# A change to a kernel

A Trainium2 kernel in raw Bass. Each change is traced through the code before it is run; then its result is given, and at the end why.

## The inputs

From the reference program:

~~~python
D_MODEL = 1024
BATCH = 1
SEQ = 1024
DEPTH = 2
GRID_W = 64
CTX_LEN = 256
N_MIXERS = 2
D_INNER = D_MODEL
HEAD_DIM = 64
N_HEADS = D_INNER // HEAD_DIM
N_FGROUPS = 8
FGROUP_DIM = D_INNER // N_FGROUPS
LORA_DECAY = 64
LORA_ICLR = 64
LORA_VRES = 32
N_DIR = 2
N_TSHIFT = 6
N_FOURIER = (DEPTH + 1) // 2
N_RWKV = DEPTH // 2
RMS_EPS = 1e-6
GN_EPS = 64e-5
kernel_name = "fnet_rwkv7_sandwich_adaln_prefix_trunk"
_drawn_inputs = setup_inputs
def setup_inputs(seed: int = 0) -> dict:
    key = jax.random.key(seed)
    ks = iter(jax.random.split(key, 40))
    nrm = lambda shape, s: jax.random.normal(next(ks), shape, jnp.float32) * s
    nv = max(N_RWKV - 1, 0)
    return {
        "x": nrm((BATCH, SEQ, D_MODEL), 1.0),
        "c": nrm((BATCH, D_MODEL), 1.0),
        "ctx": nrm((BATCH, CTX_LEN, D_MODEL), 1.0),
        "c_ctx": nrm((D_MODEL,), 1.0),
        "mod_w": nrm((DEPTH, D_MODEL, 3 * D_MODEL), D_MODEL ** -0.5),
        "mod_b": nrm((DEPTH, 3 * D_MODEL), 0.02),
        "norm_pre": 1.0 + nrm((DEPTH, D_MODEL), 0.05),
        "norm_post": 1.0 + nrm((DEPTH, D_MODEL), 0.05),
        "f_w_in": nrm((N_FOURIER, D_MODEL, 2 * D_INNER), D_MODEL ** -0.5),
        "f_w_mix": nrm((N_FOURIER, N_FGROUPS, FGROUP_DIM, FGROUP_DIM), FGROUP_DIM ** -0.5),
        "f_b_mix": nrm((N_FOURIER, D_INNER), 0.02),
        "f_w_out": nrm((N_FOURIER, D_INNER, D_MODEL), D_INNER ** -0.5),
        "r_mu": jax.random.uniform(next(ks), (N_RWKV, N_TSHIFT, D_MODEL), jnp.float32),
        "r_w_in": nrm((N_RWKV, 4, D_MODEL, D_INNER), D_MODEL ** -0.5),
        "r_w0": jax.random.uniform(next(ks), (N_RWKV, N_DIR, D_INNER), jnp.float32, minval=-3.0, maxval=0.5),
        "r_w1": nrm((N_RWKV, N_DIR, D_MODEL, LORA_DECAY), D_MODEL ** -0.5),
        "r_w2": nrm((N_RWKV, N_DIR, LORA_DECAY, D_INNER), 0.5 * LORA_DECAY ** -0.5),
        "r_a0": nrm((N_RWKV, N_DIR, D_INNER), 0.5),
        "r_a1": nrm((N_RWKV, N_DIR, D_MODEL, LORA_ICLR), D_MODEL ** -0.5),
        "r_a2": nrm((N_RWKV, N_DIR, LORA_ICLR, D_INNER), LORA_ICLR ** -0.5),
        "r_v0": nrm((nv, D_INNER), 0.5),
        "r_v1": nrm((nv, D_MODEL, LORA_VRES), D_MODEL ** -0.5),
        "r_v2": nrm((nv, LORA_VRES, D_INNER), LORA_VRES ** -0.5),
        "r_k_k": 1.0 + nrm((N_RWKV, D_INNER), 0.1),
        "r_k_a": 1.0 + nrm((N_RWKV, D_INNER), 0.1),
        "r_r_k": nrm((N_RWKV, N_HEADS, HEAD_DIM), 0.1),
        "r_ln_w": 1.0 + nrm((N_RWKV, D_INNER), 0.05),
        "r_ln_b": nrm((N_RWKV, D_INNER), 0.01),
        "r_w_out": nrm((N_RWKV, D_INNER, D_MODEL), D_INNER ** -0.5),
    }
def setup_inputs(seed=0):
    import zlib
    import numpy as np
    out = dict(_drawn_inputs(seed))
    spreads = {}
    factors = {'f_b_mix': 3.676, 'r_ln_w': 2.852, 'r_ln_b': 40.768}
    for name, (base, spread) in spreads.items():
        noise = np.random.default_rng([zlib.crc32(name.encode()), seed]).standard_normal(out[name].shape)
        drawn = base * np.exp(spread * noise) if base else spread * noise
        out[name] = __import__('jax').numpy.asarray(drawn.astype(out[name].dtype))
    for name, factor in factors.items():
        out[name] = (out[name] * factor).astype(out[name].dtype)
    return out
~~~

## The kernel

This version passes the check below. Parts that the changes do not touch are left out, as marked.

~~~python
from contextlib import ExitStack
import numpy as np
import concourse.bass as bass
from concourse import mybir
F32 = mybir.dt.float32
I32 = mybir.dt.int32
ALU = mybir.AluOpType
ACT = mybir.ActivationFunctionType
P = 128
D = 1024
KT = D // P
CTX = 256
LAT = 1024
T = CTX + LAT
HD = 64
# ... lines 16 to 18 left out
NCH = T // CH
FG = P
HALF = LAT // 2
BLK = [(0, 512), (512, 512), (1024, 256)]
RMS_EPS = 1e-6
GN_EPS = 64e-5
DECAY = float(np.exp(-0.5))
VEC = {}
for _n, _k in (("c", 1), ("c_ctx", 1), ("mod_b0", 3), ("mod_b1", 3), ("norm_pre", 2), ("norm_post", 2),
               ("f_b_mix", 1), ("mu", 6), ("w0", 2), ("a0", 2), ("k_k", 1), ("k_a", 1), ("r_k", 1),
               ("ln_w", 1), ("ln_b", 1)):
    VEC[_n] = sum(v[1] for v in VEC.values()) if VEC else 0
    VEC[_n] = (VEC[_n], _k * KT)
NVEC = sum(v[1] for v in VEC.values())
FEATS = ("kd0", "b0", "sw0", "negkk", "kd1", "b1", "sw1", "r")
NF = len(FEATS)
def lat(a):
    return slice(CTX + a, CTX + LAT)
# ... lines 37 to 44 stand in the diff
        sa_d = dram("iclr_scratch", [KT, P, NDIR, T])
        ks_d = dram("ksum_scratch", [KT, P, LAT])
        bv_d = dram("bonus_scratch", [KT, P, LAT])
        gz_d = dram("gate_scratch", [KT, P, LAT])
        fe_d = dram("feature_scratch", [KT * NCH, P, NF, CH])
# ... lines 50 to 55 left out
        ps = es.enter_context(nc.psum_tensor("ps", [P, 8, 512], F32))
        vec = es.enter_context(nc.sbuf_tensor("vec", [P, NVEC], F32))
        mod = es.enter_context(nc.sbuf_tensor("mod", [P, 2, 24, 2], F32))
        pre_s = es.enter_context(nc.sbuf_tensor("pre_s", [P, 2, KT, 2], F32))
        post_s = es.enter_context(nc.sbuf_tensor("post_s", [P, 2, KT, 2], F32))
        ones = es.enter_context(nc.sbuf_tensor("ones", [P, P], F32))
        hones = es.enter_context(nc.sbuf_tensor("hones", [P, P], F32))
        ident = es.enter_context(nc.sbuf_tensor("ident", [P, P], F32))
# ... lines 64 to 174 stand in the diff
                for k in range(KT):
                    if k >= 2:
                        v.wait_ge(h_ready, 2 * (k - 1))
                    v.tensor_tensor(xn[:, k % 2, :], src(k), rstd[:], ALU.mult).then_inc(xn_ready, 1)
            else:
                for k in range(KT):
                    act.wait_ge(xn_ready, k + 1)
                    for c, seg in ((1, slice(0, CTX)), (0, slice(CTX, T))):
                        act.activation(h[:, k, seg], xn[:, k % 2, seg], ACT.Identity,
                                       scale=pre_s[:, layer, k, c:c + 1], bias=mod[:, layer, k, c:c + 1]).then_inc(h_ready, 1)
        l0 = es.enter_context(ExitStack())
# ... lines 186 to 215 stand in the diff
            wi = sb("fw_slab", [P, 2, KT, P])
            ctab = sb("ctab", [P, 2, P])
            wmx = sb("wmix", [P, KT, P])
            cw = sb("cw", [P, KT, 2 * P])
            tl = sb("time_tab_lat", [P, KT, 2, HALF])
            alt = sb("alt", [P, 2])
            tc = sb("time_tab_ctx", [P, 2, 2, CTX])
            ub = sb("u_group", [P, T])
            zb = sb("z_group", [P, 1, T])
            ab = sb("ab_group", [P, NCH, 2 * P])
            qs = sb("q_part", [P, HALF])
            fb = sb("f_group", [P, T])
            tab_in, w_in_u, w_in_z = sem("tab_in"), sem("w_in_u"), sem("w_in_z")
            cwp, cwr = sem("cw_products"), sem("cw_ready")
            u_mm, z_mm, ab_mm, f_mm = sem("u_mm"), sem("z_mm"), sem("ab_mm"), sem("f_mm")
# ... lines 231 to 246 stand in the diff
                        sp.wait_ge(z_mm, g * 3)
                        sp.dma_start(wi[:, 1], A["fwin"][g + KT]).then_inc(w_in_z, 16)
# ... lines 249 to 261 stand in the diff
                            if half == 0:
                                pe.wait_ge(ab_out, g * 5)
                            else:
                                pe.wait_ge(f_out, g * 4)
                            for b, (a, n) in enumerate(BLK):
                                for k in range(KT):
                                    mm = pe.matmul(ps[:, b0 + b, 0:n], wi[:, half, k, :], h0[:, k, a:a + n], start=k == 0, stop=k == KT - 1)
                                mm.then_inc(done, 1)
# ... lines 270 to 281 left out
                        for t in range(KT):
                            mm = pe.matmul(ps[:, 5, CTX:CTX + 2], ab[:, 2 + t, 0:P], alt[:], start=t == 0, stop=t == KT - 1)
                        for c in range(2):
                            for t in range(2):
                                mm = pe.matmul(ps[:, 5, 0:CTX], ab[:, t, c * P:c * P + P], tc[:, t, c, :],
                                               start=c + t == 0, stop=c + t == 2)
# ... lines 288 to 297 stand in the diff
                            if b == 0:
                                act.wait_ge(ab_mm, g * 5)
                            act.activation(ub[:, a:a + n], ps[:, b, 0:n], ACT.Copy).then_inc(u_out, 1)
                        for b, (a, n) in enumerate(BLK):
                            act.wait_ge(z_mm, g * 3 + (b + 1))
                            if b == 0:
                                act.wait_ge(fg_out, g)
                            act.activation(zsig[:, a:a + n], ps[:, 3 + b, 0:n], ACT.Sigmoid).then_inc(zs_out, 1)
                        act.wait_ge(f_mm, g * 3 + 2)
                        act.activation(qs[:], ps[:, 4, :], ACT.Copy).then_inc(q_out, 1)
                @block.vector
                def _(v):
                    with v.Fori(0, KT) as g:
                        for b, (a, n) in enumerate(BLK):
                            v.wait_ge(zs_out, g * 3 + (b + 1))
                            v.tensor_tensor(zb[:, 0, a:a + n], zsig[:, a:a + n], ps[:, 3 + b, 0:n], ALU.mult).then_inc(z_out, 1)
                        for q in range(NCH // 2):
                            v.wait_ge(ab_mm, g * 5 + (q + 1))
                            v.tensor_copy(ab[:, 2 * q:2 * q + 2, :], ps[:, (6 + q) % 8, :].rearrange("p (t e) -> p t e", t=2)).then_inc(ab_out, 1)
                        v.wait_ge(f_mm, g * 3 + 3)
                        v.tensor_copy(fb[:, 0:CTX], ps[:, 5, 0:CTX]).then_inc(f_out, 1)
                        v.tensor_copy(fb[:, CTX + HALF:CTX + HALF + 1], ps[:, 5, CTX:CTX + 1]).then_inc(f_out, 1)
                        v.wait_ge(q_out, g + 1)
                        v.tensor_tensor(fb[:, CTX:CTX + HALF], ps[:, 3, :], qs[:], ALU.subtract).then_inc(f_out, 1)
                        v.tensor_tensor(fb[:, CTX + HALF + 1:T][:, ::-1], ps[:, 3, 1:HALF], qs[:, 1:HALF], ALU.add).then_inc(f_out, 1)
                        v.wait_ge(f_out, g * 4 + 4)
                        v.scalar_tensor_tensor(fgo[:, g, :], fb[:], vec[:, bass.ds(g + VEC["f_b_mix"][0], 1)], zb[:, 0, :],
                                               ALU.add, ALU.mult).then_inc(fg_out, 1)
        def out_proj(ph, tag, wts, src, dst, ntok):
            blks = [(a, min(512, ntok - a)) for a in range(0, ntok, 512)]
# ... lines 328 to 331 left out
            with nc.Block() as block:
                @block.sync
                def _(sp):
                    for s in range(2):
                        sp.dma_start(w[:, s], wts[s]).then_inc(w_in[s], 16)
                    with sp.Fori(1, KT // 2) as i:
                        for s in range(2):
                            sp.wait_ge(mm_done, i * (2 * nb) + (s - 1) * nb)
                            sp.dma_start(w[:, s], wts[i * 2 + s]).then_inc(w_in[s], 16)
# ... lines 341 to 354 left out
                def _(act):
                    with act.Fori(0, KT // 2) as i:
                        for s in range(2):
                            for b, (a, n) in enumerate(blks):
                                act.wait_ge(mm_done, i * (2 * nb) + (s * nb + b + 1))
                                act.activation(dst[:, i * 2 + s, a:a + n], ps[:, b, 0:n], ACT.Copy).then_inc(out_done, 1)
        with ExitStack() as ph:
            out_proj(ph, "l0", A["fwout"], fgo, h0, T)
# ... lines 363 to 378 stand in the diff
                            v.wait_ge(x_ready, 2 * (k - 1))
                        v.tensor_tensor(on[:, k % 2, :], h0[:, k, :], rstd[:], ALU.mult).then_inc(on_ready, 1)
                        v.wait_ge(on_ready, k + 1)
# ... lines 382 to 387 stand in the diff
            rstd, rr, f_act, f_pe, f_dve = rms_stats(ph, "pre1", lambda k: xt[:, k, :], T)
            with nc.Block() as block:
                @block.sync
                def _(sp):
                    sp.dma_start(x1_d, xt[:, :, CTX:T]).then_inc(spill, 16)
                    sp.wait_ge(spill, 16)
                @block.scalar
                def _(act):
                    f_act(act, lambda e, k: None)
                    pre_norm(None, act, 1, None, None, None, xn, xn_ready, h0, h_ready)
                @block.tensor
                def _(pe):
                    f_pe(pe)
                @block.vector
# ... lines 402 to 407 stand in the diff
            sc_, sd = sem("shift_chain"), sem("shift_done")
            pc_ = sem("shift_pool")
            with nc.Block() as block:
                @block.vector
                def _(v):
                    n = [0]
                    def link(ins):
                        n[0] += 1
                        ins.then_inc(sc_, 1)
                        v.wait_ge(sc_, n[0])
# ... lines 418 to 434 left out
        def mix(ph, tag, m, lo):
            done = sem(f"mixed_{tag}")
# ... lines 437 to 450 left out
                    def _(sp):
                        sp.dma_start(w1[:], A["w1" if m == 0 else "a1"]).then_inc(w_in, 16)
                    @block.vector
                    def _(v):
                        f_mix(v)
                    @block.tensor
                    def _(pe):
                        pe.wait_ge(w_in, 16)
                        for k in range(KT):
                            pe.wait_ge(mixed, k + 1)
                            for b, (a, n) in enumerate(BLK):
                                mm = pe.matmul(ps[:, b, 0:n], w1[:, k, :], xt[:, k, a:a + n], start=k == 0, stop=k == KT - 1)
                        mm.then_inc(mm_done, 1)
                    @block.scalar
                    def _(act):
                        act.wait_ge(mm_done, 1)
                        for b, (a, n) in enumerate(BLK):
                            act.activation(hid[:, m, a:a + n], ps[:, b, 0:n], ACT.Tanh if m == 0 else ACT.Copy).then_inc(out_done, 1)
        with ExitStack() as ph:
            w2 = ph.enter_context(nc.sbuf_tensor("lora_up", [P, 2, 2, NDIR, P], F32))
            sw = ph.enter_context(nc.sbuf_tensor("sw_out", [P, 2, NDIR, T], F32))
            sa = ph.enter_context(nc.sbuf_tensor("sa_out", [P, 2, NDIR, T], F32))
            w_in, st = [sem(f"l2_in{u}") for u in range(2)], [sem(f"l2_stored{u}") for u in range(2)]
            up_mm, up_out, zeroed = sem("l2_mm"), sem("l2_out"), sem("l2_zeroed")
            with nc.Block() as block:
# ... lines 476 to 499 left out
                def _(v):
                    v.memset(w2[:], 0.0).then_inc(zeroed, 1)
                @block.tensor
                def _(pe):
                    with pe.Fori(0, KT - 1, 2) as j:
                        for u in range(2):
                            pe.wait_ge(w_in[u], j * 16 + 32)
                            for q in range(4):
                                m, d = q // 2, q % 2
                                pe.wait_ge(up_out, (j + u) * 12 + (0, 0, 3, 6)[q])
                                for b, (a, n) in enumerate(BLK):
                                    mm = pe.matmul(ps[:, 3 * d + b, 0:n], w2[:, u, m, d, :], hid[:, m, a:a + n], start=True, stop=True)
                                mm.then_inc(up_mm, 1)
                @block.scalar
                def _(act):
                    with act.Fori(0, KT - 1, 2) as j:
                        for u in range(2):
                            act.wait_ge(st[u], j * 24)
                            for q in range(4):
                                m, d = q // 2, q % 2
                                act.wait_ge(up_mm, (j + u) * 4 + (q + 1))
                                for b, (a, n) in enumerate(BLK):
                                    act.activation((sw, sa)[m][:, u, d, a:a + n], ps[:, 3 * d + b, 0:n], ACT.Sigmoid,
                                                   bias=vec[:, bass.ds(j + (u + VEC[("w0", "a0")[m]][0] + d * KT), 1)]).then_inc(up_out, 1)
        lo_.close()
        LB = [(CTX, 512), (CTX + 512, 512)]
        with ExitStack() as ph:
            def sb(name, shape):
                return ph.enter_context(nc.sbuf_tensor(name, shape, F32))
# ... lines 529 to 531 left out
            kn, sq = sb("k_nat", [P, 2, T]), sb("kk_sq", [P, 2, T])
# ... lines 533 to 537 left out
            rk, bv, ks, vn = fo[:, 0, 0, 0:LAT], fo[:, 0, 1, 0:LAT], kn[:, 0, 0:LAT], [sa[:, u, 0:LAT] for u in range(2)]
            go, gs = [sq[:, u, 0:LAT] for u in range(2)], [am[:, u, 0:LAT] for u in range(2)]
            w_in = [sem(f"w_in{u}") for u in range(2)]
            mixed, sa_in, k_mm, k_out, n_mm, root, am_ready, kk_steps, kd_steps, kd_st, kk_st = (sem(n) for n in (
# ... lines 542 to 551 left out
            with nc.Block() as block:
# ... lines 553 to 800 left out
                def _(v):
# ... lines 802 to 852 left out
                    def bonus_out(j, u):
                        v.wait_ge(b_mm, j + 1)
                        v.wait_ge(b_st, j * 16)
                        v.tensor_tensor(pair(bv), ps[:, 3:5, :], pair(vn[u]), ALU.mult).then_inc(b_out, 1)
                    def rk_tile(j, u):
                        v.wait_ge(r_out, j * 2 + 2)
                        v.wait_ge(kv_in, j * 32 + 32)
                        v.scalar_tensor_tensor(rk, ro[u][:, 0, CTX:T], vec[:, bass.ds(j + VEC["r_k"][0], 1)], ks, ALU.mult, ALU.mult).then_inc(rkc, 1)
# ... lines 861 to 870 left out
                    def g_tile(j, u, first=False):
                        for b in range(2):
# ... lines 873 to 875 left out
                            v.tensor_tensor(go[u][:, b * 512:(b + 1) * 512], gs[u][:, b * 512:(b + 1) * 512], ps[:, b, :], ALU.mult).then_inc(g_out, 1)
                    v.wait_ge(v_st[0], KT // 2 * 32)
                    for u in range(2):
                        g_tile(u, u, True)
                    with v.Fori(2, KT - 1, 2) as j:
# ... lines 881 to 887 stand in the diff
            def sb(name, shape):
                return ph.enter_context(nc.sbuf_tensor(name, shape, F32))
            yi, bi, gi = sb("y_in", [P, NDIR, LAT]), sb("bonus_in", [P, LAT]), sb("gate_in", [P, LAT])
            y, yc, sq, sd_ = (sb(n, [P, LAT]) for n in ("y", "y_centred", "y_sq", "y_std"))
            y_in, bg_in, chain, m_mm, sqr, v_mm, root = (sem("y_in"), sem("bg_in"), sem("y_chain"), sem("mean_mm"), sem("y_sq_ready"),
                                                        sem("var_mm"), sem("y_root"))
            NL = 9
            b2 = lambda t: t[:].rearrange("p (b t) -> p b t", b=2)
            with nc.Block() as block:
                @block.sync
                def _(sp):
                    with sp.Fori(0, KT) as j:
                        sp.wait_ge(chain, j * NL)
                        for d in range(NDIR):
                            sp.dma_start(yi[:, d].rearrange("p (c t) -> p c t", t=CH), y_v[j, :, d, 2:NCH]).then_inc(y_in, 16)
                        sp.dma_start(bi[:], bv_d[j]).then_inc(bg_in, 16)
                        sp.dma_start(gi[:], gz_d[j]).then_inc(bg_in, 16)
                @block.tensor
                def _(pe):
                    with pe.Fori(0, KT) as j:
                        pe.wait_ge(chain, j * NL + 1)
                        for b in range(2):
                            mm = pe.matmul(ps[:, b, :], hones[:], y[:, b * 512:(b + 1) * 512], start=True, stop=True)
                        mm.then_inc(m_mm, 1)
                        pe.wait_ge(sqr, j + 1)
                        for b in range(2):
                            mm = pe.matmul(ps[:, 2 + b, :], hones[:], sq[:, b * 512:(b + 1) * 512], start=True, stop=True)
                        mm.then_inc(v_mm, 1)
                @block.scalar
                def _(act):
                    with act.Fori(0, KT) as j:
                        act.wait_ge(chain, j * NL + 2)
                        act.activation(sq[:], yc[:], ACT.Square).then_inc(sqr, 1)
                        act.wait_ge(v_mm, j + 1)
                        act.activation(b2(sd_), ps[:, 2:4, :], ACT.Sqrt, scale=1.0 / HD, bias=eps[:, 1:2]).then_inc(root, 1)
                @block.vector
                def _(v):
                    with v.Fori(0, KT) as j:
                        n = [0]
                        def link(ins):
                            n[0] += 1
                            ins.then_inc(chain, 1)
                            v.wait_ge(chain, j * NL + n[0])
# ... lines 931 to 945 left out
        ol = fin.enter_context(nc.sbuf_tensor("o_last", [P, KT, LAT], F32))
        with ExitStack() as ph:
            out_proj(ph, "l1", A["rwout"], gl, ol, LAT)
        with ExitStack() as ph:
            rstd, rr, f_act, f_pe, f_dve = rms_stats(ph, "post1", lambda k: ol[:, k, :], LAT)
            x1 = ph.enter_context(nc.sbuf_tensor("x1", [P, KT, LAT], F32))
            x_in, on_ready, o_ready, st = sem("x1_in"), sem("on1_ready"), sem("out_ready"), sem("out_stored")
            with nc.Block() as block:
                @block.sync
                def _(sp):
                    sp.dma_start(x1[:], x1_d).then_inc(x_in, 16)
                    for k in range(KT):
                        sp.wait_ge(o_ready, k + 1)
                        sp.dma_start(A["out"][k], x1[:, k, :]).then_inc(st, 16)
                    sp.wait_ge(st, KT * 16)
                @block.scalar
                def _(act):
                    f_act(act, lambda e, k: None)
                @block.tensor
                def _(pe):
                    f_pe(pe)
                @block.vector
                def _(v):
                    f_dve(v)
                    v.wait_ge(x_in, 16)
                    for k in range(KT):
                        v.tensor_tensor(ol[:, k, :], ol[:, k, :], rstd[:], ALU.mult).then_inc(on_ready, 1)
                        v.wait_ge(on_ready, k + 1)
                        v.scalar_tensor_tensor(x1[:, k, :], ol[:, k, :], post_s[:, 1, k, 0:1], x1[:, k, :],
                                               ALU.mult, ALU.add).then_inc(o_ready, 1)
# ... lines 976 to 996 left out
def scan(nc, es, sem, ps, A, fe_d, v_d, y_d):
    ph = es.enter_context(ExitStack())
    def sb(name, shape, dt=F32):
        return ph.enter_context(nc.sbuf_tensor(name, shape, dt))
# ... lines 1001 to 1005 left out
    ident, strict, incl, restart = tab[:, 0:64], tab[:, 64:192], tab[:, 192:448], tab[:, 448:576]
# ... lines 1007 to 1020 left out
    tab_in, msk = sem("scan_tab_in"), sem("mask_ready")
    ld_f, ld_v, y_st = [sem(f"feat_in{s}") for s in two], [sem(f"v_in{l}") for l in range(SETS)], [sem(f"y_stored{s}") for s in two]
    cum_ready, exp_ready, op_ready, sp_ready = sem("cum_ready"), sem("exp_ready"), sem("operands_ready"), sem("sp_ready")
    pa, pb, pr, psa, pst, py = (sem(n) for n in ("pe_first", "pe_second", "pe_r", "pe_sa", "pe_state", "pe_y"))
    aa, ab, ard, asa, ay = (sem(n) for n in ("act_first", "act_second", "act_r", "act_sa", "act_y"))
# ... lines 1026 to 1435 left out
def kernel(x, c, ctx, c_ctx, mod_w, mod_b, norm_pre, norm_post, f_w_in, f_w_mix, f_b_mix, f_w_out,
# ... lines 1437 to 1443 left out
    vec = np.ascontiguousarray(np.concatenate([cols(a) for a in (
# ... lines 1445 to 1447 left out
    ctab = np.stack([np.cos(cg), np.sin(cg)], axis=1) / np.sqrt(P)
# ... lines 1449 to 1460 left out
    smask = np.stack([np.repeat(m, 2, axis=1).reshape(P, 256) for m in tab_levels], axis=1)
    strict, incl = dirs(s < t, s > t), dirs(s <= t, s >= t)
    restart = np.tile(np.arange(P) % CK != 0, (P, 1))
    stab = np.concatenate([s == t, strict.reshape(P, 128), np.tile(incl.reshape(P, 128), (1, 2)), restart], axis=1)
    up = lambda w: n(w).reshape(NDIR * LORA, KT, P).transpose(1, 0, 2)
    down = lambda w: np.ascontiguousarray(n(w).reshape(NDIR, KT, P, LORA).transpose(2, 1, 0, 3).reshape(P, KT, P))
# ... lines 1467 to 1473 stand in the diff
        "stab": f(stab), "smask": f(smask),
        "ctab": f(ctab), "tlat": f(tlat), "alt": f(alt), "tctx": f(tctx),
        "w1": down(n(r_w1)[0]), "a1": down(n(r_a1)[0]),
        "w2a2": np.ascontiguousarray(np.stack([up(n(r_w2)[0]), up(n(r_a2)[0])], axis=2)),
    }
    nc = bacc.Bacc("TRN2", target_bir_lowering=False, num_devices=1)
    A = {k: nc.dram_tensor(f"in_{k}", a.shape, F32, kind="ExternalInput").ap() for k, a in arrays.items()}
    A["out"] = nc.dram_tensor("out", [KT, P, LAT], F32, kind="ExternalOutput").ap()
# ... lines 1482 to 1484 left out
~~~

## The check

Each version is built for the chip and then run in the instruction-level simulator with its race detector on. The run must end, and the outputs must be finite and agree with the reference within bounds. A version can fail by a data race, a semaphore race, a deadlock, NaN or inf, wrong values, a read of memory that it has not written, or a refusal by the build. The simulator fills memory that was never written with NaN and refuses most reads of bytes that still belong to an earlier tile.

## Change 1, to the kernel above

~~~diff
--- before.py
+++ after.py
@@ -37,8 +37,15 @@
 def build(nc, A):
     es = ExitStack()
     with es:
+        held = []
         def sem(name):
-            return es.enter_context(nc.semaphore(name))
+            held.append(nc.alloc_semaphore(name=name))
+            return held[-1]
+        def free_semaphores():
+            nc.all_engine_barrier()
+            nc.clear_and_free_semaphores(held)
+            nc.all_engine_barrier()
+            held.clear()
         def dram(name, shape):
             return nc.dram_tensor(name, shape, F32, kind="Internal").ap()
         x1_d = dram("x1_scratch", [P, KT, LAT])
@@ -64,111 +71,51 @@
         eps = es.enter_context(nc.sbuf_tensor("eps", [P, 4], F32))
         kam = es.enter_context(nc.sbuf_tensor("kam", [P, KT], F32))
         nkk = es.enter_context(nc.sbuf_tensor("nkk", [P, KT], F32))
-        const_ready = sem("const_ready")
+        cond = es.enter_context(nc.sbuf_tensor("cond", [P, KT, 2], F32))
+        sig = es.enter_context(nc.sbuf_tensor("cond_sig", [P, 2 * KT], F32))
         def vcol(name, i, n=1):
             return vec[:, bass.ds(VEC[name][0] + i, n)]
-        with ExitStack() as ph:
-            wm = ph.enter_context(nc.sbuf_tensor("mod_slab", [P, 4, KT, P], F32))
-            cond = ph.enter_context(nc.sbuf_tensor("cond", [P, KT, 2], F32))
-            sig = ph.enter_context(nc.sbuf_tensor("cond_sig", [P, 2 * KT], F32))
-            vec_in, slab_in = sem("vec_in"), [sem(f"mod_slab_in{i}") for i in range(4)]
-            cond_ready, mod_mm, mod_out, cst, vchain = sem("cond_ready"), sem("mod_mm"), sem("mod_out"), sem("cst"), sem("mod_chain")
-            cond_sig = sem("cond_sig_ready")
-            NS = 48
-            with nc.Block() as block:
-                @block.sync
-                def _(sp):
-                    sp.dma_start(vec[:], A["vec"]).then_inc(vec_in, 16)
-                    for s in range(4):
-                        sp.dma_start(wm[:, s], A["modw"][s]).then_inc(slab_in[s], 16)
-                    with sp.Fori(1, NS // 4) as i:
-                        for s in range(4):
-                            sp.wait_ge(mod_mm, i * 4 + (s - 3))
-                            sp.dma_start(wm[:, s], A["modw"][i * 4 + s]).then_inc(slab_in[s], 16)
-                @block.gpsimd
-                def _(g):
-                    g.memset(ones[:], 1.0).then_inc(cst, 1)
-                    g.memset(ident[:], 0.0).then_inc(cst, 1)
-                    g.memset(hones[:], 0.0).then_inc(cst, 1)
-                    g.memset(eps[:, 0:1], RMS_EPS).then_inc(cst, 1)
-                    g.memset(eps[:, 1:2], GN_EPS).then_inc(cst, 1)
-                    g.wait_ge(cst, 5)
-                    g.affine_select(out=ident[:], in_=ident[:], compare_op=ALU.not_equal, fill=1.0, base=0,
-                                    pattern=[[-1, P]], channel_multiplier=1).then_inc(cst, 1)
-                    g.wait_ge(cst, 6)
-                    g.memset(hones[0:HD, 0:HD], 1.0).then_inc(cst, 1)
-                    g.wait_ge(cst, 7)
-                    g.memset(hones[HD:P, HD:P], 1.0).then_inc(cst, 1)
-                @block.scalar
-                def _(act):
-                    act.wait_ge(vec_in, 16)
-                    act.activation(sig[:], vec[:, 0:2 * KT], ACT.Sigmoid).then_inc(cond_sig, 1)
-                @block.vector
-                def _(v):
-                    n = [0]
-                    def link(ins):
-                        n[0] += 1
-                        ins.then_inc(vchain, 1)
-                        v.wait_ge(vchain, n[0])
-                    v.wait_ge(vec_in, 16)
-                    link(v.tensor_scalar(kam[:], vcol("k_a", 0, KT), -1.0, 1.0, ALU.mult, ALU.add))
-                    link(v.tensor_scalar(nkk[:], vcol("k_k", 0, KT), -1.0, None, ALU.mult))
-                    v.wait_ge(cond_sig, 1)
-                    v.tensor_tensor(cond[:].rearrange("p k c -> p c k"), vec[:, 0:2 * KT].rearrange("p (c k) -> p c k", c=2),
-                                    sig[:].rearrange("p (c k) -> p c k", c=2), ALU.mult).then_inc(cond_ready, 1)
-                    mf = mod[:].rearrange("p l m c -> p (l m) c")
-                    with v.Fori(0, NS // 2) as i:
-                        for s in range(2):
-                            v.wait_ge(mod_mm, i * 2 + (s + 1))
-                            v.tensor_copy(mf[:, i * 2 + s, :], ps[:, s, 0:2]).then_inc(mod_out, 1)
-                    v.wait_ge(mod_out, NS)
-                    for c in range(2):
-                        link(v.tensor_tensor(mod[:, :, :, c], mod[:, :, :, c],
-                                             vec[:, VEC["mod_b0"][0]:VEC["mod_b0"][0] + NS].rearrange("p (l m) -> p l m", l=2), ALU.add))
-                    for c in range(2):
-                        link(v.scalar_tensor_tensor(pre_s[:, :, :, c], mod[:, :, KT:2 * KT, c], 1.0,
-                                                    vcol("norm_pre", 0, 2 * KT).rearrange("p (l k) -> p l k", l=2), ALU.add, ALU.mult))
-                        link(v.tensor_tensor(post_s[:, :, :, c], mod[:, :, 2 * KT:3 * KT, c],
-                                             vcol("norm_post", 0, 2 * KT).rearrange("p (l k) -> p l k", l=2), ALU.mult))
-                @block.tensor
-                def _(pe):
-                    pe.wait_ge(cond_ready, 1)
-                    with pe.Fori(0, NS // 4) as i:
-                        for s in range(4):
-                            pe.wait_ge(slab_in[s], i * 16 + 16)
-                            pe.wait_ge(mod_out, i * 4 + (s - 1 if s >= 2 else 0))
-                            for k in range(KT):
-                                mm = pe.matmul(ps[:, s % 2, 0:2], wm[:, s, k, :], cond[:, k, :], start=k == 0, stop=k == KT - 1)
-                            mm.then_inc(mod_mm, 1)
-        stat_sems = {n: sem(n) for n in ("sq_ready", "sq_used", "sum_ready", "root", "rstd_ready")}
-        stat_base = {n: 0 for n in stat_sems}
+        def mod_chunk(pe, k, c, bank, slab):
+            q = 32 * (c % 4)
+            return pe.matmul(ps[q:q + 2, bank, :], cond[:, k, :], slab, start=k == 0, stop=k == KT - 1)
+        def mod_turn(pe, bank, rows):
+            for m in range(4):
+                mm = pe.transpose(ps[:, bank, m * P:m * P + P], rows[:, m * P:m * P + P], ident[:])
+            return mm
+        def mod_bias(v, l, c, m0, n, bank, done):
+            i = ps[:, bank, :].rearrange("p (m q r) -> p q m r", m=4, q=4)[:, 0:n, :, c]
+            o = mod[:, l, m0:m0 + 4 * n, c].rearrange("p (q m) -> p q m", m=4)
+            b = vec[:, VEC["mod_b0"][0] + 24 * l + m0:VEC["mod_b0"][0] + 24 * l + m0 + 4 * n].rearrange("p (q m) -> p q m", m=4)
+            v.tensor_tensor(o, i, b, ALU.add).then_inc(done, 1)
+        def mod_pre(v, l, c, done):
+            v.scalar_tensor_tensor(pre_s[:, l, :, c], mod[:, l, KT:2 * KT, c], 1.0, vcol("norm_pre", l * KT, KT), ALU.add, ALU.mult).then_inc(done, 1)
+        def mod_post(v, l, c, done):
+            v.tensor_tensor(post_s[:, l, :, c], mod[:, l, 2 * KT:3 * KT, c], vcol("norm_post", l * KT, KT), ALU.mult).then_inc(done, 1)
         def rms_stats(ph, tag, src, ntok, loads=None):
             blks = [(a, min(512, ntok - a)) for a in range(0, ntok, 512)]
             sq = ph.enter_context(nc.sbuf_tensor(f"sq_{tag}", [P, 2, ntok], F32))
             rstd = ph.enter_context(nc.sbuf_tensor(f"rstd_{tag}", [P, ntok], F32))
-            s, base = stat_sems, dict(stat_base)
-            for n, count in (("sq_ready", KT), ("sq_used", KT), ("sum_ready", 1), ("root", len(blks)), ("rstd_ready", 1)):
-                stat_base[n] += count
+            s = {n: sem(f"{n}_{tag}") for n in ("sq_ready", "sq_used", "sum_ready", "root", "rstd_ready")}
             def scalar(act, ready):
                 for k in range(KT):
                     ready(act, k)
                     if k >= 2:
-                        act.wait_ge(s["sq_used"], base["sq_used"] + (k - 1))
+                        act.wait_ge(s["sq_used"], (k - 1))
                     act.activation(sq[:, k % 2, :], src(k), ACT.Square).then_inc(s["sq_ready"], 1)
-                act.wait_ge(s["sum_ready"], base["sum_ready"] + 1)
+                act.wait_ge(s["sum_ready"], 1)
                 for b, (a, n) in enumerate(blks):
                     act.activation(rstd[:, a:a + n], ps[:, b, 0:n], ACT.Sqrt, scale=1.0 / D, bias=eps[:, 0:1]).then_inc(s["root"], 1)
             def tensor(pe):
                 for k in range(KT):
-                    pe.wait_ge(s["sq_ready"], base["sq_ready"] + (k + 1))
+                    pe.wait_ge(s["sq_ready"], (k + 1))
                     for b, (a, n) in enumerate(blks):
                         mm = pe.matmul(ps[:, b, 0:n], ones[:], sq[:, k % 2, a:a + n], start=k == 0, stop=k == KT - 1)
                     mm.then_inc(s["sq_used"], 1)
                 pe.matmul(ps[:, 7, 0:2], ones[:], ones[:, 0:2], start=True, stop=True).then_inc(s["sum_ready"], 1)
             def vector(v):
-                v.wait_ge(s["root"], base["root"] + len(blks))
+                v.wait_ge(s["root"], len(blks))
                 v.reciprocal(rstd[:], rstd[:]).then_inc(s["rstd_ready"], 1)
-                v.wait_ge(s["rstd_ready"], base["rstd_ready"] + 1)
+                v.wait_ge(s["rstd_ready"], 1)
             return rstd, s["rstd_ready"], scalar, tensor, vector
         def pre_norm(v, act, layer, src, rstd, rstd_ready, xn, xn_ready, h, h_ready, spill=None):
             if v is not None:
@@ -186,30 +133,7 @@
         xt = l0.enter_context(nc.sbuf_tensor("xt", [P, KT, T], F32))
         fgo = l0.enter_context(nc.sbuf_tensor("fgo", [P, KT, T], F32))
         h0 = l0.enter_context(nc.sbuf_tensor("h0", [P, KT, T], F32))
-        with ExitStack() as ph:
-            x_in = [sem(f"x_in{i}") for i in range(2)]
-            xn = ph.enter_context(nc.sbuf_tensor("xn0", [P, 2, T], F32))
-            xn_ready, h_ready = sem("xn0_ready"), sem("h0_ready")
-            rstd, rr, f_act, f_pe, f_dve = rms_stats(ph, "pre0", lambda k: xt[:, k, :], T)
-            with nc.Block() as block:
-                @block.sync
-                def _(sp):
-                    for i in range(2):
-                        ks = slice(i * KT // 2, (i + 1) * KT // 2)
-                        sp.dma_start(xt[:, ks, :], A["xt"][ks].rearrange("k p t -> p k t")).then_inc(x_in[i], 16)
-                @block.scalar
-                def _(act):
-                    f_act(act, lambda e, k: e.wait_ge(x_in[k // (KT // 2)], 16))
-                    pre_norm(None, act, 0, None, None, None, xn, xn_ready, h0, h_ready)
-                @block.tensor
-                def _(pe):
-                    f_pe(pe)
-                @block.vector
-                def _(v):
-                    for i in range(2):
-                        v.wait_ge(x_in[i], 16)
-                    f_dve(v)
-                    pre_norm(v, None, 0, lambda k: xt[:, k, :], rstd, rr, xn, xn_ready, h0, h_ready)
+        flat_go = fgo[:].rearrange("p k t -> p (k t)")
         with ExitStack() as ph:
             def sb(name, shape):
                 return ph.enter_context(nc.sbuf_tensor(name, shape, F32))
@@ -231,16 +155,152 @@
             u_out, zs_out, ab_out, q_out, f_out, fg_out, z_out = (sem("u_out"), sem("zs_out"), sem("ab_out"), sem("q_out"), sem("f_out"),
                                                                   sem("fg_out"), sem("z_out"))
             zsig = zb[:, 0, :]
+            NM, NG = 3, 4
+            slab = [flat_go[:, s * 2048:(s + 1) * 2048] for s in range(NM)]
+            gslab = [flat_go[:, NM * 2048 + s * 1024:NM * 2048 + (s + 1) * 1024] for s in range(NG)]
+            sq = ab[:].rearrange("p c e -> p (c e)").rearrange("p (s t) -> p s t", s=2)
+            rstd, rows, grows = ub, qs, fb
+            vec_in, x_in = sem("vec_in"), [sem(f"x_in{k}") for k in range(KT)]
+            slab_in, gslab_in = [sem(f"mod_slab_in{s}") for s in range(NM)], [sem(f"gate_slab_in{s}") for s in range(NG)]
+            cst, cond_sig, cond_ready, cleared, scaled = sem("cst"), sem("cond_sig_ready"), sem("cond_ready"), sem("banks_cleared"), sem("k_scaled")
+            mod_mm, mod_rows, mod_mt, mod_done = sem("mod_mm"), sem("mod_rows"), sem("mod_turned"), sem("mod_done")
+            gate_mm, gate_rows, gate_mt, gate_done = sem("gate_mm"), sem("gate_rows"), sem("gate_turned"), sem("gate_done")
+            sq_ready, sq_used, root, rstd_ready, xn_ready = sem("sq0_ready"), sem("sq0_used"), sem("root0"), sem("rstd0_ready"), sem("xn0_ready")
+            h_act, h_dve = sem("h0_by_act"), sem("h0_by_dve")
+            SEG = ((1, slice(0, CTX)), (0, slice(CTX, T)))
             with nc.Block() as block:
                 @block.sync
                 def _(sp):
+                    sp.dma_start(vec[:], A["vec"]).then_inc(vec_in, 16)
                     sp.dma_start(ctab[:], A["ctab"]).then_inc(tab_in, 16)
                     sp.dma_start(wmx[:], A["wmix"]).then_inc(tab_in, 16)
+                    for k in range(KT):
+                        sp.dma_start(xt[:, k, :], A["xt"][k]).then_inc(x_in[k], 16)
+                        if k >= NM:
+                            sp.wait_ge(mod_mm, k - NM + 1)
+                        sp.dma_start(slab[k % NM], A["modw"][0, k, :, 0:2048]).then_inc(slab_in[k % NM], 16)
+                    for k in range(KT):
+                        if k >= NG:
+                            sp.wait_ge(gate_mm, k - NG + 1)
+                        sp.dma_start(gslab[k % NG], A["modw"][0, k, :, 2048:3072]).then_inc(gslab_in[k % NG], 16)
+                    sp.dma_start(wi[:, 0], A["fwin"][0]).then_inc(w_in_u, 16)
+                    sp.dma_start(wi[:, 1], A["fwin"][KT]).then_inc(w_in_z, 16)
                     sp.dma_start(tl[:], A["tlat"]).then_inc(tab_in, 16)
                     sp.dma_start(alt[:], A["alt"]).then_inc(tab_in, 16)
                     sp.dma_start(tc[:], A["tctx"]).then_inc(tab_in, 16)
-                    sp.dma_start(wi[:, 0], A["fwin"][0]).then_inc(w_in_u, 16)
-                    sp.dma_start(wi[:, 1], A["fwin"][KT]).then_inc(w_in_z, 16)
+                @block.gpsimd
+                def _(g):
+                    g.memset(ones[:], 1.0).then_inc(cst, 1)
+                    g.memset(ident[:], 0.0).then_inc(cst, 1)
+                    g.memset(hones[:], 0.0).then_inc(cst, 1)
+                    g.memset(eps[:, 0:1], RMS_EPS).then_inc(cst, 1)
+                    g.memset(eps[:, 1:2], GN_EPS).then_inc(cst, 1)
+                    g.wait_ge(cst, 5)
+                    g.affine_select(out=ident[:], in_=ident[:], compare_op=ALU.not_equal, fill=1.0, base=0,
+                                    pattern=[[-1, P]], channel_multiplier=1).then_inc(cst, 1)
+                    g.wait_ge(cst, 6)
+                    g.memset(hones[0:HD, 0:HD], 1.0).then_inc(cst, 1)
+                    g.wait_ge(cst, 7)
+                    g.memset(hones[HD:P, HD:P], 1.0).then_inc(cst, 1)
+                @block.scalar
+                def _(act):
+                    act.wait_ge(vec_in, 16)
+                    act.activation(sig[:], vec[:, 0:2 * KT], ACT.Sigmoid).then_inc(cond_sig, 1)
+                    act.wait_ge(cst, 8)
+                    for g in range(KT):
+                        act.wait_ge(cwp, g + 1)
+                        act.activation(cw[:, g, :], ps[:, 6 - g % 2 * 4, 0:256], ACT.Copy).then_inc(cwr, 1)
+                    for k in range(KT):
+                        act.wait_ge(x_in[k], 16)
+                        if k >= 2:
+                            act.wait_ge(sq_used, k - 1)
+                        act.activation(sq[:, k % 2, :], xt[:, k, :], ACT.Square).then_inc(sq_ready, 1)
+                    act.wait_ge(sq_used, KT)
+                    for b, (a, n) in enumerate(BLK):
+                        act.activation(rstd[:, a:a + n], ps[:, 3 + b, 0:n], ACT.Sqrt, scale=1.0 / D, bias=eps[:, 0:1]).then_inc(root, 1)
+                    act.wait_ge(mod_done, 6)
+                    act.wait_ge(xn_ready, KT)
+                    for k in range(0, KT, 2):
+                        for c, s in SEG:
+                            act.activation(h0[:, k, s], h0[:, k, s], ACT.Identity, scale=pre_s[:, 0, k, c:c + 1], bias=mod[:, 0, k, c:c + 1]).then_inc(h_act, 1)
+                    act.wait_ge(cwr, KT)
+                    act.wait_ge(h_act, KT)
+                @block.vector
+                def _(v):
+                    v.memset(ps[:, 0:2, :], 0.0).then_inc(cleared, 1)
+                    v.wait_ge(vec_in, 16)
+                    v.tensor_scalar(kam[:], vcol("k_a", 0, KT), -1.0, 1.0, ALU.mult, ALU.add).then_inc(scaled, 1)
+                    v.tensor_scalar(nkk[:], vcol("k_k", 0, KT), -1.0, None, ALU.mult).then_inc(scaled, 1)
+                    v.wait_ge(cond_sig, 1)
+                    v.tensor_tensor(cond[:].rearrange("p k c -> p c k"), vec[:, 0:2 * KT].rearrange("p (c k) -> p c k", c=2),
+                                    sig[:].rearrange("p (c k) -> p c k", c=2), ALU.mult).then_inc(cond_ready, 1)
+                    for b, (a, n) in enumerate(BLK):
+                        v.wait_ge(root, b + 1)
+                        v.reciprocal(rstd[:, a:a + n], rstd[:, a:a + n]).then_inc(rstd_ready, 1)
+                    v.wait_ge(rstd_ready, len(BLK))
+                    for k in range(KT):
+                        v.wait_ge(x_in[k], 16)
+                        v.tensor_tensor(h0[:, k, :], xt[:, k, :], rstd[:], ALU.mult).then_inc(xn_ready, 1)
+                    v.wait_ge(mod_mm, KT)
+                    v.tensor_copy(rows[:], ps[:, 0, :]).then_inc(mod_rows, 1)
+                    v.wait_ge(mod_mt, 1)
+                    for c in range(2):
+                        mod_bias(v, 0, c, 0, 4, 7, mod_done)
+                    v.wait_ge(mod_done, 2)
+                    for c in range(2):
+                        mod_pre(v, 0, c, mod_done)
+                    v.wait_ge(mod_done, 4)
+                    for c in range(2):
+                        v.tensor_copy(sig[:, c:c + 1], pre_s[:, 0, 0, c:c + 1]).then_inc(mod_done, 1)
+                    v.wait_ge(xn_ready, KT)
+                    for k in range(1, KT, 2):
+                        for c, s in SEG:
+                            v.tensor_scalar(h0[:, k, s], h0[:, k, s], pre_s[:, 0, k, c:c + 1], mod[:, 0, k, c:c + 1], ALU.mult, ALU.add).then_inc(h_dve, 1)
+                    v.wait_ge(gate_mm, KT)
+                    v.tensor_copy(grows[:, 0:512], ps[:, 1, :]).then_inc(gate_rows, 1)
+                    v.wait_ge(gate_mt, 1)
+                    for c in range(2):
+                        mod_bias(v, 0, c, 16, 2, 7, gate_done)
+                    v.wait_ge(gate_done, 2)
+                    for c in range(2):
+                        mod_post(v, 0, c, gate_done)
+                    v.wait_ge(gate_done, 4)
+                    v.wait_ge(scaled, 2)
+                    v.wait_ge(h_dve, KT)
+                @block.tensor
+                def _(pe):
+                    pe.wait_ge(tab_in, 32)
+                    for g in range(KT):
+                        if g >= 2:
+                            pe.wait_ge(cwr, g - 1)
+                        for c in range(2):
+                            mm = pe.matmul(ps[:, 6 - g % 2 * 4, c * P:c * P + P], ctab[:, c, :], wmx[:, g, :], start=True, stop=True)
+                        mm.then_inc(cwp, 1)
+                    pe.wait_ge(cst, 8)
+                    pe.wait_ge(cond_ready, 1)
+                    pe.wait_ge(cleared, 1)
+                    for k in range(KT):
+                        pe.wait_ge(slab_in[k % NM], k // NM * 16 + 16)
+                        for c in range(4):
+                            mm = mod_chunk(pe, k, c, 0, slab[k % NM][:, c * 512:c * 512 + 512])
+                        mm.then_inc(mod_mm, 1)
+                        pe.wait_ge(sq_ready, k + 1)
+                        for b, (a, n) in enumerate(BLK):
+                            mm = pe.matmul(ps[:, 3 + b, 0:n], ones[:], sq[:, k % 2, a:a + n], start=k == 0, stop=k == KT - 1)
+                        mm.then_inc(sq_used, 1)
+                    pe.wait_ge(mod_rows, 1)
+                    mod_turn(pe, 7, rows[:]).then_inc(mod_mt, 1)
+                    for k in range(KT):
+                        pe.wait_ge(gslab_in[k % NG], k // NG * 16 + 16)
+                        for c in range(2):
+                            mm = mod_chunk(pe, k, 4 + c, 1, gslab[k % NG][:, c * 512:c * 512 + 512])
+                        mm.then_inc(gate_mm, 1)
+                    pe.wait_ge(gate_rows, 1)
+                    pe.wait_ge(mod_done, 2)
+                    mod_turn(pe, 7, grows[:, 0:512]).then_inc(gate_mt, 1)
+            with nc.Block() as block:
+                @block.sync
+                def _(sp):
                     with sp.Fori(1, KT) as g:
                         sp.wait_ge(u_mm, g * 3)
                         sp.dma_start(wi[:, 0], A["fwin"][g]).then_inc(w_in_u, 16)
@@ -249,13 +309,6 @@
                 @block.tensor
                 def _(pe):
                     pe.wait_ge(tab_in, 80)
-                    for g in range(KT):
-                        if g >= 4:
-                            pe.wait_ge(cwr, g - 3)
-                        for c in range(2):
-                            mm = pe.matmul(ps[:, g % 4, c * P:c * P + P], ctab[:, c, :], wmx[:, g, :], start=True, stop=True)
-                        mm.then_inc(cwp, 1)
-                    pe.wait_ge(cwr, KT)
                     with pe.Fori(0, KT) as g:
                         for half, win, done, b0 in ((0, w_in_u, u_mm, 0), (1, w_in_z, z_mm, 3)):
                             pe.wait_ge(win, g * 16 + 16)
@@ -288,10 +341,6 @@
                         mm.then_inc(f_mm, 1)
                 @block.scalar
                 def _(act):
-                    for g in range(KT):
-                        act.wait_ge(cwp, g + 1)
-                        act.activation(cw[:, g, :], ps[:, g % 4, 0:2 * P], ACT.Copy).then_inc(cwr, 1)
-                    act.wait_ge(cwr, KT)
                     with act.Fori(0, KT) as g:
                         for b, (a, n) in enumerate(BLK):
                             act.wait_ge(u_mm, g * 3 + (b + 1))
@@ -363,16 +412,35 @@
         with ExitStack() as ph:
             rstd, rr, f_act, f_pe, f_dve = rms_stats(ph, "post0", lambda k: h0[:, k, :], T)
             on = ph.enter_context(nc.sbuf_tensor("on0", [P, 2, T], F32))
-            on_ready, x_ready, on_chain = sem("on0_ready"), sem("x1_ready"), sem("on0_chain")
+            rows = ph.enter_context(nc.sbuf_tensor("mod_rows1", [P, 2, 512], F32))
+            on_ready, x_ready = sem("on0_ready"), sem("x1_ready")
+            slab = [flat_go[:, s * 3072:(s + 1) * 3072] for s in range(3)]
+            slab_in, mod_mm, mod_rows, mod_mt, mod_done, cleared = [sem(f"mod1_slab_in{s}") for s in range(3)], sem("mod1_mm"), sem("mod1_rows"), sem("mod1_turned"), sem("mod1_done"), sem("mod1_cleared")
             with nc.Block() as block:
+                @block.sync
+                def _(sp):
+                    for k in range(KT):
+                        if k >= 3:
+                            sp.wait_ge(mod_mm, k - 2)
+                        sp.dma_start(slab[k % 3], A["modw"][1, k]).then_inc(slab_in[k % 3], 16)
                 @block.scalar
                 def _(act):
                     f_act(act, lambda e, k: None)
                 @block.tensor
                 def _(pe):
                     f_pe(pe)
+                    pe.wait_ge(cleared, 1)
+                    for k in range(KT):
+                        pe.wait_ge(slab_in[k % 3], k // 3 * 16 + 16)
+                        for c in range(6):
+                            mm = mod_chunk(pe, k, c, 4 + c // 4, slab[k % 3][:, c * 512:c * 512 + 512])
+                        mm.then_inc(mod_mm, 1)
+                    for i in range(2):
+                        pe.wait_ge(mod_rows, 1)
+                        mod_turn(pe, 6 - i * 3, rows[:, i, :]).then_inc(mod_mt, 1)
                 @block.vector
                 def _(v):
+                    v.memset(ps[:, 4:6, :], 0.0).then_inc(cleared, 1)
                     f_dve(v)
                     for k in range(KT):
                         if k >= 2:
@@ -382,6 +450,17 @@
                         for c, seg in ((1, slice(0, CTX)), (0, slice(CTX, T))):
                             v.scalar_tensor_tensor(xt[:, k, seg], on[:, k % 2, seg], post_s[:, 0, k, c:c + 1], xt[:, k, seg],
                                                    ALU.mult, ALU.add).then_inc(x_ready, 1)
+                    v.wait_ge(mod_mm, KT)
+                    v.tensor_copy(rows[:], ps[:, 4:6, :]).then_inc(mod_rows, 1)
+                    for i, (m0, n) in enumerate(((0, 4), (16, 2))):
+                        v.wait_ge(mod_mt, i + 1)
+                        for c in range(2):
+                            mod_bias(v, 1, c, m0, n, 6 - i * 3, mod_done)
+                    v.wait_ge(mod_done, 4)
+                    for c in range(2):
+                        mod_pre(v, 1, c, mod_done)
+                        mod_post(v, 1, c, mod_done)
+                    v.wait_ge(mod_done, 8)
         with ExitStack() as ph:
             xn = ph.enter_context(nc.sbuf_tensor("xn1", [P, 2, T], F32))
             xn_ready, h_ready, spill = sem("xn1_ready"), sem("h1_ready"), sem("x1_spilled")
@@ -402,6 +481,7 @@
                 def _(v):
                     f_dve(v)
                     pre_norm(v, None, 1, lambda k: xt[:, k, :], rstd, rr, xn, xn_ready, h0, h_ready)
+        free_semaphores()
         GW = 64
         with ExitStack() as ph:
             nb_ = ph.enter_context(nc.sbuf_tensor("neighbours", [P, 2, T], F32))
@@ -881,7 +961,9 @@
                         for u in range(2):
                             g_tile(j + u, u)
         l0.close()
+        free_semaphores()
         scan(nc, es, sem, ps, A, fe_d, v_d, y_d)
+        free_semaphores()
         fin = es.enter_context(ExitStack())
         gl = fin.enter_context(nc.sbuf_tensor("gated", [P, KT, LAT], F32))
         with ExitStack() as ph:
@@ -1467,7 +1549,7 @@
     arrays = {
         "vec": vec,
         "xt": np.ascontiguousarray(np.concatenate([n(ctx)[0], n(x)[0]], axis=0).T.reshape(KT, P, T)),
-        "modw": np.ascontiguousarray(n(mod_w).reshape(2, KT, P, 24, P).transpose(0, 3, 2, 1, 4).reshape(48, P, KT, P)),
+        "modw": np.ascontiguousarray(n(mod_w).reshape(2, KT, P, 3 * D)),
         "fwin": slabs(n(f_w_in)[0], 2 * KT), "fwout": slabs(n(f_w_out)[0], KT), "rwout": slabs(n(r_w_out)[0], KT),
         "rwin": np.concatenate([slabs(n(r_w_in)[0, i], KT) for i in (1, 2, 0, 3)], axis=0),
         "wmix": np.ascontiguousarray(n(f_w_mix)[0].transpose(1, 0, 2)),
~~~

### Trace

**1. Hunks in order.**
- `sem`: now `nc.alloc_semaphore` into `held`. `free_semaphores` is barrier, clear and free, barrier.
- Setup: `cond`, `sig` become permanent. The old modulation block goes. `mod_chunk`, `mod_turn`, `mod_bias`, `mod_pre`, `mod_post` are new. `rms_stats` gets five semaphores per tag.
- The old pre0 block goes. `flat_go` views `fgo`.
- Fourier phase: a new first block. It uses banks 0, 1 (modulation), 2, 6 (cw), 3 to 5 (sums) and 7 (transposes), plus `slab`, `gslab`, `ab`, `ub`, `qs`, `fb`, `h0`.
- Second block: the cw products and copies are removed.
- post0: layer 1 modulation, banks 4, 5, 6, 3, with `rows` [P,2,512].
- Three `free_semaphores()` calls. `modw` becomes [2,8,128,3072].

**2. Shapes and views.** `fgo` holds 8*1280 = 10240 floats per partition. `slab` takes 3*2048 = 6144 and `gslab` 4*1024 = 4096, ending at exactly 10240. In post0, 3*3072 = 9216 fits. `NCH // 2` trips with `ab_mm` counted by 5 give NCH = 10, so `ab` has 10*256 = 2560 = 2*1280 floats, the size of `sq`. `A["modw"][0, k, :, 0:2048]` is [128,2048], and row k*128+p is the contraction index that `cond[:, k, :]` carries.

**3. Values of the new modulation.** `mod_chunk` has stationary [128,2] and moving [128,512], and its output is at partitions 32*(c%4) and the next. Row r is c for 0 and c_ctx for 1. After the transpose, bank column m*128 + 32q + r at partition p holds chunk q, element m*128+p. `mod_bias` splits `(m q r)` with r = 32, takes q below n and r = c, and writes `m0 + 4q + m`. For the gate, chunks 4 and 5 use quadrants 0 and 1 with m0 = 16, n = 2: entries 16 to 23. `SEG` gives c = 1 to the context, as before.

**4. Does `start=k == 0` in four chunks of one bank clear a neighbour's sum?** The Trainium skill's PSUM page gives the zero region as bank times the quadrants written. Chunks 0 to 3 lie in four quadrants, so k = 1..7 accumulate on their own sums. These are column tiles, which that page allows in one bank together. Starts 0, 32, 64, 96 are legal.

**5. Unwritten PSUM rows.** `tensor_copy(rows[:], ps[:, 0, :])` reads all 128 partitions, of which matmuls write eight. `v.memset(ps[:, 0:2, :], 0.0).then_inc(cleared, 1)` wrote the rest, and `pe.wait_ge(cleared, 1)` precedes the first chunk. No accumulation touches those partitions, and the zeros keep the transpose product finite. Bank 1 is covered by the same memset; post0 clears 4 and 5 likewise.

**6. Loads.** Slab k = 3 waits `mod_mm` >= 1, k = 7 waits 5. PE waits 16, 16, 16, 32, 32, 32, 48, 48 on `slab_in[k % 3]`. The earlier DMA on a semaphore was consumed before the next is issued, so no count is filled by a later load. Gate slabs: k = 4 waits `gate_mm` 1, k = 7 waits 4. post0: k = 3 waits 1, k = 7 waits 5.
Can `tab_in` >= 32 be met by `tl`, `alt` or `tc`? They are issued after `gate_mm` >= 4, which PE reaches only past its own wait for 32.

**7. cw products.** Banks alternate 6, 2. For g = 2 PE waits `cwr` 1, for g = 7 it waits 6, so the bank's previous reader has finished. Scalar waits `cst` 8 first, and gpsimd depends on nobody. Scalar's closing wait for `cwr` 8 and the block end cover the wait removed from the second block.

**8. Statistics and h0.** Square k = 2 waits `sq_used` 1, k = 7 waits 6: the right slot. Scalar waits for 8, and matmuls complete in order, so banks 3 to 5 are final without the old dummy matmul. `eps` is covered by `cst` 8. Vector reciprocates block b after `root` b+1, waits `rstd_ready` 3, and writes `h0`. Even tiles go to scalar after `xn_ready` 8 and `mod_done` 6; odd ones to vector after `mod_done` 4 and `xn_ready` 8. Each counts 4*2 = 8.
`mod_done` runs 2 (bias), 4 (pre), 6 (sig copies). The overwritten `sig` was read for `cond`, which precedes `mod_mm` 8 through PE's wait on `cond_ready`.

**9. Bank 7 and the shared tensors.** Gate transposes wait `gate_rows` 1 and `mod_done` 2, so both biases have left bank 7. Vector writes `mod` entries 16 to 23 while scalar reads 0 to 7: disjoint bytes. `mod_post` follows `gate_done` 2. `qs` and `fb` are free until the second block.

**10. Cycle check.** SP waits `mod_mm`; PE for step k needs `sq_ready` k, hence x tile k-1, issued before the blocking wait. Scalar reaches Sqrt without vector except through `cond` and `cleared`, both early. Vector waits `root`, then `mod_mm`, both already coming; PE waits `mod_rows`, which vector gives. It ends.

**11. Second block.** `wi` for g = 0 is loaded in the first block; PE waits 16. `Fori(1, KT)` continues at 32. PE waits `tab_in` 80: five loads. `fgo` is overwritten only after the first block.

**12. post0.** Sums are in banks 0 to 2 and the dummy in 7, so 3 to 6 are free. The slabs overwrite `fgo` after the block that read it. Transposes go to 6 and 3 on `mod_mt` 1 and 2; vector reads 6 while PE writes 3. `mod_done` reaches 4, then 8. `pre_s[:, 1]` and `mod[:, 1]` are ready for pre1, and `post_s[:, 0]` was finished in the Fourier phase.

**13. Semaphore freeing.** Could a late increment follow the clear? In pre1 the last `h_ready` increments have no waiter, but h0 is read by other engines in later blocks on the strength of block ends, and a barrier stands before the clear too. The spill is waited with 16. Region one's DMAs are all awaited on the printed lines; the tails of the two later regions are left out. The new region holds about 80 names, fewer than the 256 on the core, of which some are reserved.

**14. Space.** xt, fgo, h0: 122880. Phase: 8192+1024+4096+8192+32768+8+4096+5120+5120+10240+2048+5120 = 86024. Permanent: 896+384+256+1536+16+32+32+128 = 3280. The sum is 212184 against about 212,800, about 600 bytes spare. The change adds 128. Padding `alt` and `eps` to 32 would add 40. Lines 50 to 55 are not visible.

**15. Weighing.** No fault is met. The riskiest access is the whole-bank read of `ps[:, 0, :]`, closed by the memset with `pe.wait_ge(cleared, 1)`; next is the clear of semaphores, closed by the barrier before it. What remains open is the unseen tails and the narrow space. The forecast is a pass.

Verdict before the run: it passes the check (chance of passing: 84 in 100).

### Result

The version passed the check. It also gave the right result on a Trainium2 chip.

## Why change 1 passed

A near version failed with a data race:

~~~text
PsumBankConflict: PSUM bank conflict (core 0): Activation READ(ps) and the earlier PE WRITE(ps) both use PSUM bank 6, partitions 0-31, and nothing orders them: the earlier instruction is PE instruction #64 and engine Activation is only synchronized with PE instructions through #62.
Prior Instruction I-315 :  PE Matmult out=[dt.float32@ps_set+3456:[[4096, 128], [1, 128]]] in=[dt.float32@wmix_set+128:[[1024, 128], [1, 128]], dt.float32@ctab_set+128:[[256, 128], [1, 128]]] start_tensor_calc=True stop_tensor_calc=True tile_size=(128, 128) tile_position=(0, 0)  update:S[cw_products]++1
[cut]
~~~

From that version to this one (the hunks that bear on the fault; 2 others are left out):

~~~diff
--- before.py
+++ after.py
@@ -208,4 +208,7 @@
                     act.activation(sig[:], vec[:, 0:2 * KT], ACT.Sigmoid).then_inc(cond_sig, 1)
                     act.wait_ge(cst, 8)
+                    for g in range(KT):
+                        act.wait_ge(cwp, g + 1)
+                        act.activation(cw[:, g, :], ps[:, 6 - g % 2 * 4, 0:256], ACT.Copy).then_inc(cwr, 1)
                     for k in range(KT):
                         act.wait_ge(x_in[k], 16)
@@ -221,7 +224,4 @@
                         for c, s in SEG:
                             act.activation(h0[:, k, s], h0[:, k, s], ACT.Identity, scale=pre_s[:, 0, k, c:c + 1], bias=mod[:, 0, k, c:c + 1]).then_inc(h_act, 1)
-                    for g in range(KT):
-                        act.wait_ge(cwp, g + 1)
-                        act.activation(cw[:, g, :], ps[:, 6, g % 2 * 256:g % 2 * 256 + 256], ACT.Copy).then_inc(cwr, 1)
                     act.wait_ge(cwr, KT)
                     act.wait_ge(h_act, KT)
@@ -270,4 +270,11 @@
                 @block.tensor
                 def _(pe):
+                    pe.wait_ge(tab_in, 32)
+                    for g in range(KT):
+                        if g >= 2:
+                            pe.wait_ge(cwr, g - 1)
+                        for c in range(2):
+                            mm = pe.matmul(ps[:, 6 - g % 2 * 4, c * P:c * P + P], ctab[:, c, :], wmx[:, g, :], start=True, stop=True)
+                        mm.then_inc(cwp, 1)
                     pe.wait_ge(cst, 8)
                     pe.wait_ge(cond_ready, 1)
@@ -284,11 +291,4 @@
                     pe.wait_ge(mod_rows, 1)
                     mod_turn(pe, 7, rows[:]).then_inc(mod_mt, 1)
-                    pe.wait_ge(tab_in, 32)
-                    for g in range(KT):
-                        if g >= 2:
-                            pe.wait_ge(cwr, g - 1)
-                        for c in range(2):
-                            mm = pe.matmul(ps[:, 6, g % 2 * 256 + c * P:g % 2 * 256 + c * P + P], ctab[:, c, :], wmx[:, g, :], start=True, stop=True)
-                        mm.then_inc(cwp, 1)
                     for k in range(KT):
                         pe.wait_ge(gslab_in[k % NG], k // NG * 16 + 16)
~~~

The cw products are the easiest place to break. PE runs one product ahead of the reader: for g it waits only for `cwr` g-1, so product g may be written while Activation copies g-1. The two must therefore lie in different banks. `ps[:, 6 - g % 2 * 4, 0:256]` and the matching matmul output put even g in bank 6 and odd g in bank 2. Bank 6 is written again at g = 2, after `cwr` 1.

The near version had the same waits but used `ps[:, 6, g % 2 * 256 ...]`: two halves of one bank. The message's prior output offset is 3456 = 6*512 + 384, with wmix at +128 and ctab at +128: g = 1, c = 1. PE #64 carries it. Activation, synchronised through #62, had waited for product 0 and was likely copying it. The columns are disjoint, yet the message counts the bank. The skill's PSUM page agrees: two engines on one bank and quadrant collide even at disjoint columns, and the chip raises an error. The near version on a chip: not run.

The products also moved to the front of PE and Activation; whether the `ctab` and `wmx` loads moved too is not printed. The message does not blame that order.

The trace in hindsight. The forecast was right. Step 7 decided it: "Banks alternate 6, 2", with waits of 1 at g = 2 and 6 at g = 7, which recount correctly. Step 15 ranked other accesses as riskiest, though the near version failed at step 7's place.

Step 13 is false where it says "Region one's DMAs are all awaited on the printed lines": the PE waits on `w_in` in `out_proj` stand in left-out lines. Its count of about 80 names holds: 79, with four of them (`w_in` twice, `mm_done`, `out_done`) taken from their uses, since `out_proj`'s declarations are unseen.

Step 14's sum recounts to 212184 bytes, about 600 spare, but rested on unseen lines 50 to 55. The pass settles the space and the semaphore clears in the checker, and the unseen tails with them.

To carry over. When PE runs one product ahead of the engine that empties PSUM, check that the two products lie in different banks (or quadrants), since separate column halves of one bank do not keep the engines apart.
